# A change to a kernel

A Trainium2 kernel in raw Bass for eight cores. Each change is traced through the code before it is run; then its result is given, and at the end why.

## The inputs

From the reference program:

~~~python
D_MODEL = 1024
BATCH = 16
SEQ = 2048
DEPTH = 4
N_MIXERS = 3
D_FF = 4 * D_MODEL
N_GROUPS = 4
GROUP_DIM = D_MODEL // N_GROUPS
POOL_WINDOWS = (2, 4, 8, 16)
CONV_WIDTH = 31
CONV_PAD = CONV_WIDTH // 2
D_CONV = D_MODEL
NORM_EPS = 1e-6
LN_EPS = 1e-5
RES_SCALE = (2 * DEPTH) ** -0.5
kernel_name = 'hybrid_pool_conv_fourier_encoder'
def setup_inputs(seed: int = 0) -> dict:
    key = jax.random.key(seed)
    keys = iter(jax.random.split(key, 64))
    f32 = jnp.float32
    def dense(shape, fan_in, scale=1.0):
        return jax.random.normal(next(keys), shape, f32) * (scale * fan_in ** -0.5)
    def gain(n):
        return 1.0 + 0.02 * jax.random.normal(next(keys), (n,), f32)
    def bias(n):
        return 0.02 * jax.random.normal(next(keys), (n,), f32)
    inp = {'x': jax.random.normal(next(keys), (BATCH, SEQ, D_MODEL), f32)}
    def mlp_params(i):
        inp[f'l{i}_norm_mlp'] = gain(D_MODEL)
        inp[f'l{i}_mlp_up'] = dense((D_MODEL, D_FF), D_MODEL)
        inp[f'l{i}_mlp_down'] = dense((D_FF, D_MODEL), D_FF, RES_SCALE)
    def pool_params(i):
        inp[f'l{i}_norm_mix'] = gain(D_MODEL)
        inp[f'l{i}_pool_w_in'] = dense((D_MODEL, D_MODEL), D_MODEL)
        inp[f'l{i}_pool_w_group'] = dense((N_GROUPS, GROUP_DIM, GROUP_DIM), GROUP_DIM)
        inp[f'l{i}_pool_scale'] = gain(D_MODEL)
        inp[f'l{i}_pool_w_out'] = dense((D_MODEL, D_MODEL), D_MODEL, RES_SCALE)
        mlp_params(i)
    def conv_params(i):
        inp[f'l{i}_norm_mix'] = gain(D_MODEL)
        inp[f'l{i}_conv_w_in'] = dense((D_MODEL, 2 * D_CONV), D_MODEL)
        inp[f'l{i}_conv_dw'] = dense((CONV_WIDTH, D_CONV), CONV_WIDTH)
        inp[f'l{i}_conv_dw_bias'] = bias(D_CONV)
        inp[f'l{i}_conv_ln_g'] = gain(D_CONV)
        inp[f'l{i}_conv_ln_b'] = bias(D_CONV)
        inp[f'l{i}_conv_w_out'] = dense((D_CONV, D_MODEL), D_CONV, RES_SCALE)
        mlp_params(i)
    def fourier_params(i):
        inp[f'l{i}_norm_mix'] = gain(D_MODEL)
        inp[f'l{i}_fourier_w_in'] = dense((D_MODEL, D_MODEL), D_MODEL)
        inp[f'l{i}_fourier_w_out'] = dense((D_MODEL, D_MODEL), D_MODEL, RES_SCALE)
        mlp_params(i)
    pool_params(0)
    conv_params(1)
    fourier_params(2)
    pool_params(3)
    inp['final_norm'] = gain(D_MODEL)
    return inp
~~~

## The kernel

This version passes the check below. Parts that the changes do not touch are left out, as marked.

~~~python
import math
import numpy as np
import ml_dtypes
import concourse.bass as bass
import concourse.mybir as mybir
from concourse.bass_utils import run_bass_kernel_spmd
F32 = mybir.dt.float32
BF16 = mybir.dt.bfloat16
AF = mybir.ActivationFunctionType
ALU = mybir.AluOpType
POOL_WINDOWS = (2, 4, 8, 16)
CONV_W = 31
CONV_PAD = 15
NORM_EPS = 1e-6
LN_EPS = 1e-5
TT = 512
GRAN = 256
class Cfg:
    def __init__(self, S=2048, D=1024, FF=4096, NSEQ=2, kinds=("pool", "conv", "four", "pool"),
                 layer_ids=None, final=True, SL=512, arena_bytes=220160, dma_scratch=8192):
        self.S, self.D, self.FF, self.NSEQ = S, D, FF, NSEQ
        self.kinds = tuple(kinds)
        self.layer_ids = tuple(layer_ids) if layer_ids is not None else tuple(range(len(kinds)))
        self.final = final
        self.DC = D // 128
        self.GC = self.DC // 4
        self.DG = D // 4
        self.NT = S // TT
# ... lines 29 to 33 left out
def vec_layout(cfg):
    lay, off = {}, 0
    def put(name, n):
        nonlocal off
        lay[name] = off
        off += n
    DC = cfg.DC
    for kind, li in zip(cfg.kinds, cfg.layer_ids):
# ... lines 42 to 54 left out
    for kind, li in zip(cfg.kinds, cfg.layer_ids):
# ... lines 56 to 66 left out
def pack_vecs(cfg, inputs):
    lay, nv = vec_layout(cfg)
    DC = cfg.DC
    V = np.zeros((128, nv), np.float32)
    def colmajor(v):
        return np.asarray(v, np.float32).reshape(DC, 128).T
    for name, off in lay.items():
# ... lines 74 to 89 left out
def const_tables(cfg):
# ... lines 91 to 96 left out
    DG, GC, S, TC, NT = cfg.DG, cfg.GC, cfg.S, cfg.TC, cfg.NT
# ... lines 98 to 111 left out
    def trig(f, tt_, kk):
        return f(2.0 * np.pi * ((np.outer(tt_, kk) % S).astype(np.float64)) / S)
# ... lines 114 to 119 left out
    def chunks(x):
        return x.reshape(x.shape[0] // 128, 128, x.shape[1]).transpose(1, 0, 2).reshape(128, -1)
# ... lines 122 to 126 left out
class Prog:
    ENG = ("pe", "act", "dve", "pool", "sp")
    def __init__(self):
        self.ops = {e: [] for e in self.ENG}
        self.lastw = {}
        self.readers = {}
        self.chan_ops = {}
        self.gcache = {}
        self.seq = 0
# ... lines 136 to 145 left out
        off = ap.offset % pstep if pstep > 0 else ap.offset
# ... lines 147 to 163 left out
    def add(self, eng, build, reads=(), writes=(), chan=None, group=None):
        op = Op()
        op.eng, op.build, op.chan, op.group, op.signal = eng, build, chan, group, False
# ... lines 167 to 169 left out
        def dep(d):
            if d is None:
                return
            if d.chan is None and d.eng == "pe" and eng == "pe" and chan is None:
                return
            if chan is not None and d.chan == chan and d.group == group:
                return
            key = ("c", d.chan) if d.chan else ("e", d.eng)
            cur = deps.get(key)
            if cur is None or d.seq > cur.seq:
                deps[key] = d
# ... lines 181 to 238 left out
    def sem_keys(self):
        keys = [("e", e) for e in self.ENG if any(o.chan is None for o in self.ops[e])]
        keys += [("c", ch) for ch in self.chan_ops]
        return keys
# ... lines 243 to 248 left out
            def body(eng, ops=ops, e=e):
                for op in ops:
                    for key, val in op.waits:
                        eng.wait_ge(sems[key], val)
                    ins = op.build(eng)
                    if op.chan:
                        ins.then_inc(sems[("c", op.chan)], 16)
                    elif op.signal:
                        ins.then_inc(sems[("e", e)], 1)
                if e == "sp":
                    for key, val in final_waits:
                        eng.wait_ge(sems[key], val)
            getattr(block, attr[e])(body)
def al(x, a=GRAN):
    return (x + a - 1) // a * a
class Rot:
    def __init__(self, items):
        self.items = list(items)
        self.i = 0
    def next(self):
        v = self.items[self.i % len(self.items)]
        self.i += 1
        return v
class Builder:
    def __init__(self, cfg):
        self.cfg = cfg
        self.P = Prog()
        self.nc = bass.Bass("TRN2", target_bir_lowering=False, dynamic_dma_scratch_size=cfg.dma_scratch)
        self.out_final = []
    def mm(self, out, lhsT, rhs, start, stop):
        self.P.add("pe", lambda e: e.matmul(out, lhsT, rhs, start=start, stop=stop),
                   reads=[lhsT, rhs], writes=[out])
    def act(self, out, in_, func, bias=None, scale=None, eng="act"):
        reads = [in_]
        kw = {}
        if bias is not None:
            kw["bias"] = bias
            if not isinstance(bias, (int, float)):
                reads.append(bias)
        if scale is not None:
            kw["scale"] = scale
            if not isinstance(scale, (int, float)):
                reads.append(scale)
        self.P.add(eng, lambda e: e.activation(out, in_, func, **kw), reads=reads, writes=[out])
    def tt(self, out, in0, in1, op, eng="dve"):
        self.P.add(eng, lambda e: e.tensor_tensor(out, in0, in1, op), reads=[in0, in1], writes=[out])
    def ts(self, out, in0, s1, op0, s2=None, op1=None, eng="dve"):
        reads = [in0] + [s for s in (s1, s2) if s is not None and not isinstance(s, (int, float))]
        if op1 is None:
            self.P.add(eng, lambda e: e.tensor_scalar(out, in0, s1, None, op0), reads=reads, writes=[out])
        else:
            self.P.add(eng, lambda e: e.tensor_scalar(out, in0, s1, s2, op0, op1), reads=reads, writes=[out])
    def scan(self, out, in0, in1):
        self.P.add("dve", lambda e: e.tensor_tensor_scan(out, in0, in1, 0.0, ALU.add, ALU.subtract),
                   reads=[in0, in1], writes=[out])
    def stt(self, out, in0, scalar, in1, op0, op1, eng="dve"):
        reads = [in0, in1] + ([] if isinstance(scalar, (int, float)) else [scalar])
        self.P.add(eng, lambda e: e.scalar_tensor_tensor(out, in0, scalar, in1, op0, op1),
                   reads=reads, writes=[out])
    def copy(self, out, in_, eng="dve"):
        if eng == "act":
            self.act(out, in_, AF.Copy)
        else:
            self.P.add(eng, lambda e: e.tensor_copy(out, in_), reads=[in_], writes=[out])
    def recip(self, out, in_):
        self.P.add("dve", lambda e: e.reciprocal(out, in_), reads=[in_], writes=[out])
    def memset(self, ap, val, eng="dve"):
        self.P.add(eng, lambda e: e.memset(ap, val), writes=[ap])
    def dma(self, q, chan, group, out, in_, **kw):
        return self.P.add(q, lambda e: e.dma_start(out=out, in_=in_, **kw), reads=[in_], writes=[out],
                          chan=chan, group=group)
    def view(self, off, dtype, dims):
        esz = 2 if dtype == BF16 else 4
        n = 1
        for d in dims:
            n *= d
        nb = n * esz
        assert off % 4 == 0 and nb % 4 == 0, (off, nb)
        assert off + nb <= self.cfg.arena_bytes, ("arena overflow", off, nb, self.cfg.arena_bytes)
        ap = self.arena[:, off // 4:(off + nb) // 4]
        if dtype != F32:
            ap = ap.bitcast(dtype)
        if len(dims) == 2:
            ap = ap.rearrange("p (a b) -> p a b", a=dims[0])
        elif len(dims) == 3:
            ap = ap.rearrange("p (a b c) -> p a b c", a=dims[0], b=dims[1])
        return ap
    def slab_plan(self):
        cfg = self.cfg
        D, DC, FF, SL, S = cfg.D, cfg.DC, cfg.FF, cfg.SL, cfg.S
        W = self.wdram
# ... lines 340 to 342 left out
        def rows(ap):
            return ap.rearrange("(kc p) n -> p kc n", p=128)
# ... lines 345 to 395 left out
    def w_get(self, *key):
        self.w_issue()
        return self.w_map[(self.seq_i,) + key][1]
    def w_release(self, *key):
        slot, _v = self.w_map[(self.seq_i,) + key]
        self.w_free[slot] = True
        self.w_issue()
    def vcol(self, name, c, n=1):
        o = self.vlay[name] + c
        return self.VEC[:, o:o + n]
    class NormState:
        def __init__(self, gname, final=False, seq=0, late=False):
            self.gname, self.final, self.seq, self.late = gname, final, seq, late
            self.pending = []
            self.pooled = set()
            self.xsrc = {}
            self.rsrc = None
            self.deferred = []
            self.done = set()
            self.after = None
            self.dst = {}
            self.pool_tiles = [True] * 4
    def square_sum(self, n, j, c, pooled):
        sl = slice(j * TT, (j + 1) * TT)
        def dst(k):
            if n.late:
                return self.SQT[:, k, :]
            return n.scr[:, k, :] if n.final and j == 3 else self.H[:, k, sl]
# ... lines 424 to 427 left out
        if c == self.cfg.DC - 1:
            if pooled:
# ... lines 430 to 432 left out
                self.copy(hi, self.ACC, eng="pool")
                self.tt(lo, self.ACC, hi, ALU.subtract, eng="pool")
                n.pooled.add(j)
            n.pending.append(j)
    def pre_chunk(self, n, j, c, pooled=True):
        self.square_sum(n, j, c, pooled)
        if n.late:
            sl = slice(j * TT, (j + 1) * TT)
            self.act(self.H[:, c, sl], self.X[:, c, sl], AF.Copy, scale=self.vcol(n.gname, c))
    def emit_pre(self, n, j):
        for c in range(self.cfg.DC):
            self.pre_chunk(n, j, c, False)
    def flush_stats(self, n):
        cfg = self.cfg
        if not n.pending:
            return
        j = n.pending.pop(0)
        sl = slice(j * TT, (j + 1) * TT)
        bank = self.rotS.next()
        if j in n.pooled:
            self.mm(bank, self.ONES, self.HL[0], True, False)
            self.mm(bank, self.ONES, self.HL[1], False, True)
            self.hl_used = False
        else:
            for c in range(cfg.DC):
                if n.late:
                    sq = self.SQT[:, c, :]
                else:
                    sq = n.scr[:, c, :] if n.final and j == 3 else self.H[:, c, sl]
                self.mm(bank, self.ONES, sq, c == 0, c == cfg.DC - 1)
        r = self.RT[j] if n.late or n.final and j < 3 or n.rsrc and j < 2 else bank
        self.act(r, bank, AF.Ln, bias=self.vcol("eps", 0), scale=1.0 / cfg.D)
        self.act(r, r, AF.Exp, scale=-0.5)
        if n.late:
            n.done.add(j)
            return
        if n.final:
            tail = n.after is None and j == cfg.NT - 1
            o = n.dst[j]
            if j < cfg.NT - 1:
                shape = [128, cfg.DC, TT]
                self.tt(o, self.X[:, :, sl], r.unsqueeze(1).broadcast_to(shape), ALU.mult, eng="pool")
                self.tt(o, o, self.vcol(n.gname, 0, cfg.DC).unsqueeze(2).broadcast_to(shape), ALU.mult, eng="pool")
            for c in range(cfg.DC):
                if j == cfg.NT - 1:
                    self.stt(o[:, c, :], self.X[:, c, sl], self.vcol(n.gname, c), r, ALU.mult, ALU.mult)
                if tail and c % 2 == 1 or not tail and c == cfg.DC - 1:
                    c0 = c - 1 if tail else 0
                    self.out_final.append(self.dma(
                        "sp", f"out{j}", ("o", n.seq, j),
                        self.outT[n.seq][c0 * 128:(c + 1) * 128, sl].rearrange("(c p) t -> p c t", p=128),
                        o[:, c0:c + 1, :]))
            if n.after is not None:
                self.load_x_tile(n.seq + 1, j)
            n.done.add(j)
            return
        def scale(c):
            x = n.xsrc[j][:, c, :] if j in n.xsrc else self.X[:, c, sl]
            self.stt(self.H[:, c, sl], x, self.vcol(n.gname, c), r, ALU.mult, ALU.mult)
            if c == cfg.DC - 1:
                n.done.add(j)
        self.dveq += [(scale, c) for c in range(cfg.DC)]
    def fin_hook(self, six, j, dc):
        n = self.nxt
        a = n.after
        if six and (dc == 3 and j in (1, 2) or dc == 7 and j == 3):
            self.flush_stats(n)
            if a is not None and j == 2:
                a.xsrc[2] = n.dst[0]
                self.dma("sp", "xs", ("xs", n.seq), n.dst[0],
                         self.xT[n.seq + 1][:, 2 * TT:3 * TT].rearrange("(c p) t -> p c t", p=128))
        if a is not None:
            if dc == 7 and six and j >= 2:
                self.emit_pre(a, j - 2)
            if dc == 3 and not six and j >= 2:
                self.flush_stats(a)
                if j == 3:
                    self.emit_pre(a, 2)
        if dc == 7 and not six:
            if j == 3:
                self.dve_pop()
            if j == 3 and a is not None:
                a.xsrc[3] = self.w_map[(n.seq + 1, self.cfg.layer_ids[0], "x")][1][0]
                self.emit_pre(a, 3)
                n.dst[3] = a.xsrc[3]
            self.emit_pre(n, j)
    def dve_pop(self, k=None):
        while self.dveq and k != 0:
            f, c = self.dveq.pop(0)
            f(c)
            k = None if k is None else k - 1
    def flush_post(self, n):
        self.flush_stats(n)
        self.dve_pop()
    def flush_now(self):
        self.flush_post(self.cur)
    def load_x_tile(self, s, j):
        sl = slice(j * TT, (j + 1) * TT)
        self.dma("sp", f"xin{j}", ("x", s, j), self.X[:, :, sl],
                 self.xT[s][:, sl].rearrange("(c p) t -> p c t", p=128))
    def _ready(self, n, j, drain=True):
        if n is None:
            return
        if self.h_free:
            self.flush_stats(n)
            if drain:
                self.dve_pop()
            self.emit_pre(n, j)
        else:
            n.deferred.append(j)
    def x_ready(self, j):
        self._ready(self.nxt, j)
    def drain(self, n):
        if n is None:
            return
        assert self.h_free
        while n.deferred:
            self.flush_post(n)
            self.emit_pre(n, n.deferred.pop(0))
    def need_H(self, j):
        n = self.cur
        while j not in n.done:
            assert self.h_free
            if self.dveq:
                self.dve_pop()
            elif n.pending:
                self.flush_post(n)
            elif n.deferred:
                self.emit_pre(n, n.deferred.pop(0))
            else:
                raise AssertionError(("H tile never produced", j))
    def mlp(self, li, order):
        cfg = self.cfg
        DC, SL, NT = cfg.DC, cfg.SL, cfg.NT
        FCS = SL // 128
        nslab = cfg.FF // SL
        assert nslab >= 2
        flex = self.FLEX
        A = [self.view(flex + i * FCS * TT * 2, BF16, (FCS, TT)) for i in range(2)]
        toff = flex + 2 * FCS * TT * 2
        Tr = Rot([self.view(toff + i * TT * 4, F32, (TT,)) for i in range(3)])
        assert toff + 3 * TT * 4 <= self.RT_OFF and nslab == 8
        last = nslab - 2
        steps = [(s, j) for s in range(last) for j in order]
        steps += [(s, j) for j in range(NT) for s in (last, last + 1)]
        def up(i):
            s, j = steps[i]
            wu = self.w_get(li, s)[0]
            sl = slice(j * TT, (j + 1) * TT)
            a = A[i % 2]
            if s == 0:
                self.need_H(j)
            for fc in range(FCS):
                bank = self.rotU.next()
                for kc in range(DC):
                    self.mm(bank, wu[:, kc, fc * 128:(fc + 1) * 128], self.H[:, kc, sl], kc == 0, kc == DC - 1)
                t = Tr.next()
                self.stt(t, bank, 0.0, self.RT[j], ALU.max, ALU.mult)
                self.act(a[:, fc, :], t, AF.Square)
                self.dve_pop(1)
        def down(i):
            s, j = steps[i]
            wd = self.w_get(li, s)[1]
            sl = slice(j * TT, (j + 1) * TT)
            a = A[i % 2]
            for dc in range(DC):
                bank = self.rotD.next()
                for fc in range(FCS):
                    self.mm(bank, wd[:, fc, dc * 128:(dc + 1) * 128], a[:, fc, :], fc == 0, fc == FCS - 1)
                self.tt(self.X[:, dc, sl], self.X[:, dc, sl], bank, ALU.add)
                if dc % 2:
                    self.dve_pop(1)
                if s == nslab - 1 and self.nxt is not None and not self.nxt.final:
                    self.pre_chunk(self.nxt, j, dc, self.nxt.pool_tiles[j])
                if self.nxt is not None and self.nxt.final:
                    if s >= last:
                        self.fin_hook(s == last, j, dc)
                elif s == last and dc == 3 and self.nxt is not None:
                    self.flush_stats(self.nxt)
            if (s, j) == steps[i] and (i + 1 == len(steps) or all(t[0] != s for t in steps[i + 1:])):
                self.w_release(li, s)
        up(0)
        for i in range(len(steps)):
            if i + 1 < len(steps):
                up(i + 1)
            if i == 0 and self.cur.deferred:
                n = self.cur
                t = n.deferred.pop()
                self.flush_stats(n)
                for c in range(DC):
                    self.square_sum(n, t, c, True)
            down(i)
    def pool_layer(self, li):
        cfg = self.cfg
        DC, GC, DG, S, NT = cfg.DC, cfg.GC, cfg.DG, cfg.S, cfg.NT
        PL = 16
        L = PL + S + 8
        off = self.FLEX
        NU = 4
# ... lines 632 to 636 left out
        off = self.FLEX_END - L * 4 - DC * DG * 2
        T = self.view(off, F32, (L,))
        WGT = self.view(off, F32, (DC, DG)); off += L * 4
        WGS = self.view(off, BF16, (DC, DG)); off += DC * DG * 2
        assert off <= self.FLEX_END and self.FLEX + DC * S * 2 + NU * L * 4 <= self.FLEX_END - L * 4 - DC * DG * 2
        (win,) = self.w_get(li, "in")
        if self.fin is None:
            self.dma("sp", "wgt", (li, self.seq_i), WGT, self.wdram[f"l{li}_pool_w_gt"])
        eo = self.vlay["edges"]
        chunks = [g * GC + oc for g in range(3, -1, -1) for oc in range(GC)]
# ... lines 647 to 649 left out
        def stageA(i, tiles):
            ci = chunks[i]
            u = Ub[i % NU]
            for j in tiles:
                self.need_H(j)
                bank = self.rotA.next()
                for kc in range(DC):
                    self.mm(bank, win[:, kc, ci * 128:(ci + 1) * 128], self.H[:, kc, j * TT:(j + 1) * TT],
                            kc == 0, kc == DC - 1)
                self.act(u[:, PL + j * TT:PL + (j + 1) * TT], bank, AF.Copy)
        def stageB(i):
            ci = chunks[i]
# ... lines 662 to 677 left out
            el = self.VEC[:, eo + g * 16:eo + g * 16 + w].rearrange("p (a b) -> p a b", a=2)
            self.tt(ee, ee, el, ALU.mult)
            self.stt(Pm[:, ci, :], tw, 1.0 / w, u[:, PL:PL + S], ALU.mult, ALU.subtract)
        def compose(g):
            bs = []
            for mc in range(GC):
                for nh in range(2):
                    bank = self.rotA.next()
                    for kd in range(GC):
                        self.mm(bank, WGS[:, g * GC + kd, mc * 128:(mc + 1) * 128],
                                wout[:, g * GC + kd, nh * 512:(nh + 1) * 512], kd == 0, kd == GC - 1)
                    bs.append((mc, nh, bank))
            for mc, nh, bank in bs:
                self.act(wout[:, g * GC + mc, nh * 512:(nh + 1) * 512], bank, AF.Copy)
        first = self.seq_i == 0 and li == cfg.layer_ids[0]
        begun = {}
        if self.fin is not None:
            for j in range(NT - 1):
                for i in range(NU):
                    stageA(i, [j])
                if j < 2:
                    self.flush_stats(self.cur)
                    self.dve_pop()
                if j == 0:
                    self.dma("sp", "wgt", (li, self.seq_i), WGT, self.wdram[f"l{li}_pool_w_gt"])
                if j == 1:
                    self.flush_stats(self.fin)
                    self.fin = None
                    self.w_release(li, "x")
            begun = {i: NT - 1 for i in range(NU)}
        elif first:
            for j in range(NT - 1):
                for i in range(NU):
# ... lines 711 to 718 left out
        for i in range(DC):
            stageA(i, range(begun.get(i, 0), NT))
            if i == 0:
                for kc in range(DC):
                    self.act(WGS[:, kc, :], WGT[:, kc, :], AF.Copy, scale=self.vcol(f"l{li}_pool_scale", kc))
            stageB(i)
            if i == 5:
                (wout,) = self.w_get(li, "out")
            if i == 6:
                compose(3)
        for g in (2, 1, 0):
            compose(g)
        self.w_release(li, "in")
        ebanks = [self.rotA.next() for _ in range(6)]
        for n, ci in enumerate(chunks):
            for oc in range(6):
                self.mm(ebanks[oc], wout[:, ci, oc * 128:(oc + 1) * 128], Pm[:, ci, 0:TT], n == 0, n == DC - 1)
        for j in range(NT):
            sl = slice(j * TT, (j + 1) * TT)
            for oc in range(DC):
                if j == 0 and oc < 6:
                    bank = ebanks[oc]
                else:
                    bank = self.rotA.next()
                    for kc in range(DC):
                        self.mm(bank, wout[:, kc, oc * 128:(oc + 1) * 128], Pm[:, kc, sl], kc == 0, kc == DC - 1)
                self.tt(self.X[:, oc, sl], self.X[:, oc, sl], bank, ALU.add)
                if oc == DC - 1:
                    self.flush_stats(self.nxt)
                self.pre_chunk(self.nxt, j, oc)
        self.w_release(li, "out")
    def conv_layer(self, li):
        cfg = self.cfg
        DC, S, NT, D = cfg.DC, cfg.S, cfg.NT, cfg.D
        P8, NQ = 8, 5
        NG, TAU = D // 16, S // P8
        VW = TAU + 4
        base = self.H_OFF
        vp0 = base + DC * S * 2
        for i in range(NG // 2):
            assert base + (i + 1) * 2 * TAU * 4 <= vp0 + (2 * i + 2) * VW * 2
        VP = self.view(vp0, BF16, (NG, VW))
        CP = self.view(base, F32, (NG, TAU))
        r2 = al(vp0 + NG * VW * 2)
        off = r2
        VS = []
        for _i in range(2):
            VS.append(self.view(off, BF16, (P8, TAU))); off += S * 2
        SG = Rot([self.view(off + i * TT * 4, F32, (TT,)) for i in range(2)]); off += 2 * TT * 4
        WSEL = self.view(off, BF16, (NG * NQ, P8)); off += NG * NQ * P8 * 2
        TW = []
        NTW = 9
        for _i in range(NTW):
            TW.append(self.view(off, BF16, (2 * NQ, 16, P8))); off += 2 * NQ * 128 * 2
        SQP = []
        for _i in range(3):
            SQP.append(self.view(off, BF16, (2, 2, TAU))); off += 4 * TAU * 2
        assert off <= self.FLEX_END, (off, self.FLEX_END)
        off = r2
        ST = self.view(off, BF16, (DC, P8, TAU)); off += DC * S * 2
        SP2 = []
        for _i in range(8):
            SP2.append(self.view(off, BF16, (2, TAU))); off += 2 * TAU * 2
        MEAN = self.view(off, F32, (TAU,)); off += TAU * 4
        RSTD = self.view(off, F32, (TAU,)); off += TAU * 4
        MSQ = self.ACC[:, 0:TAU]
        assert off <= self.FLEX_END, (off, self.FLEX_END)
        self.memset(VP[:, :, 0:2], 0.0, eng="pool")
        self.memset(VP[:, :, VW - 2:VW], 0.0, eng="pool")
        self.dma("pool", "wx", (li, self.seq_i), WSEL, self.wdram[f"l{li}_conv_wsel"].rearrange(
            "p (a b) -> p a b", b=P8))
        wo0 = self.w_get(li, "in", 0), self.w_get(li, "in", 1)
        def build(i):
            self.tt(TW[i % NTW], self.MASK.rearrange("p (a b) -> p a b", a=16).unsqueeze(1)
                    .broadcast_to([128, 2 * NQ, 16, P8]),
                    WSEL[:, i * 2 * NQ:(i + 1) * 2 * NQ, :].unsqueeze(2).broadcast_to([128, 2 * NQ, 16, P8]),
                    ALU.mult, eng="pool" if i < NTW or i % 3 == 0 else "dve")
        def glu(c, tiles, pops=0):
            cs = slice((c % 4) * 128, (c % 4 + 1) * 128)
            wv, wgt = [w[:, :, cs] for w in wo0[c // 4]]
            v = VS[c % 2].rearrange("p s t -> p t s")
            for j in tiles:
                sl = slice(j * TT, (j + 1) * TT)
                self.need_H(j)
                bv = self.rotA.next()
                bg = self.rotA.next()
                for kc in range(DC):
                    self.mm(bg, wgt[:, kc, :], self.H[:, kc, sl], kc == 0, kc == DC - 1)
                for kc in range(DC):
                    self.mm(bv, wv[:, kc, :], self.H[:, kc, sl], kc == 0, kc == DC - 1)
                sg = SG.next()
                self.act(sg, bg, AF.Sigmoid)
                self.tt(v[:, j * 64:(j + 1) * 64, :], bv.rearrange("p (t s) -> p t s", s=P8),
                        sg.rearrange("p (t s) -> p t s", s=P8), ALU.mult)
                self.dve_pop(pops)
        def spread(c):
            for g in range(8):
                self.dma("sp", f"vp{c % 2}", (li, self.seq_i, c), VP[:, c * 8 + g, 2:2 + TAU],
                         VS[c % 2][16 * g:16 * g + 16, :, :])
        glu(0, [0, 1])
        self.flush_stats(self.cur)
        glu(0, [2], 2)
        glu(1, range(NT - 1), 2)
# ... lines 822 to 826 left out
        for c in range(2, DC):
# ... lines 828 to 832 left out
            if c % 4 == 3:
                self.w_release(li, "in", c // 4)
        (wout,) = self.w_get(li, "out")
        sbank = self.rotS.next()
        def stats(i):
            sq = SQP[i % 3]
            for h in range(2):
                self.mm(sbank, self.RONE, sq[:, h, :, :], i == 0 and h == 0, i == NG // 2 - 1 and h == 1)
        for i in range(NG // 2):
            bank = self.rotA.next()
            T = TW[i % NTW]
            for h in range(2):
                for q in range(NQ):
                    self.mm(bank[:, h * TAU:(h + 1) * TAU], T[:, h * NQ + q, :, :], VP[:, 2 * i + h, q:q + TAU],
                            q == 0, q == NQ - 1)
            if i + NTW < NG // 2:
                build(i + NTW)
            c2 = CP[:, 2 * i:2 * i + 2, :]
            self.tt(c2, bank.rearrange("p (a b) -> p a b", a=2),
                    self.vcol(f"l{li}_dwb", 2 * i, 2).unsqueeze(2).broadcast_to([128, 2, TAU]), ALU.add)
            self.copy(SQP[i % 3][:, :, 0, :], c2, eng="dve" if i % 4 == 3 else "act")
            self.act(SQP[i % 3][:, :, 1, :], c2, AF.Square)
            if i >= 2:
                stats(i - 2)
        stats(NG // 2 - 2)
        stats(NG // 2 - 1)
        self.ts(MEAN, sbank[:, 0:TAU], 1.0 / D, ALU.mult)
        self.tt(MSQ, MEAN, MEAN, ALU.mult)
        self.stt(RSTD, sbank[:, TAU:2 * TAU], 1.0 / D, MSQ, ALU.mult, ALU.subtract)
        self.act(RSTD, RSTD, AF.Ln, bias=self.vcol("eps", 1))
        self.act(RSTD, RSTD, AF.Exp, scale=-0.5)
        mb = MEAN.unsqueeze(1).broadcast_to([128, 2, TAU])
        rb = RSTD.unsqueeze(1).broadcast_to([128, 2, TAU])
        ebanks = [self.rotA.next() for _ in range(6)] + [self.rotS.next() for _ in range(2)]
        on_pool = range(2, NG // 2, 3)
        for i in on_pool:
            c2 = CP[:, 2 * i:2 * i + 2, :]
            self.tt(c2, c2, mb, ALU.subtract, eng="pool")
            self.tt(c2, c2, rb, ALU.mult, eng="pool")
        for i in range(NG // 2):
            c2 = CP[:, 2 * i:2 * i + 2, :]
            if i not in on_pool:
                self.tt(c2, c2, mb, ALU.subtract)
                self.tt(c2, c2, rb, ALU.mult)
            for h in range(2):
                g = 2 * i + h
                self.act(SP2[i % 8][:, h, :], c2[:, h, :], AF.Silu, bias=self.vcol(f"l{li}_lnb", g),
                         scale=self.vcol(f"l{li}_lng", g))
                c, gg = divmod(g, 8)
                self.dma("sp", f"sp{c % 2}", (li, self.seq_i, c), ST[16 * gg:16 * gg + 16, c, :, :],
                         SP2[i % 8][:, h, :])
            if i % 4 == 3:
                c = i // 4
                for oc in range(DC):
                    self.mm(ebanks[oc], wout[:, c, oc * 128:(oc + 1) * 128], ST[:, c, :, 0:64], c == 0, c == DC - 1)
        for j in range(NT):
            sl = slice(j * TT, (j + 1) * TT)
            for oc in range(DC):
                if j == 0:
                    bank = ebanks[oc]
                else:
                    bank = self.rotA.next()
                    for kc in range(DC):
                        self.mm(bank, wout[:, kc, oc * 128:(oc + 1) * 128], ST[:, kc, :, j * 64:(j + 1) * 64],
                                kc == 0, kc == DC - 1)
                x = self.X[:, oc, sl].rearrange("p (t s) -> p t s", s=P8)
                self.tt(x, x, bank.rearrange("p (s t) -> p t s", s=P8), ALU.add)
                if oc == DC - 1:
                    self.flush_stats(self.nxt)
                self.pre_chunk(self.nxt, j, oc)
        self.w_release(li, "out")
    def four_layer(self, li):
        cfg = self.cfg
        DC, GC, DG, S, NT, D = cfg.DC, cfg.GC, cfg.DG, cfg.S, cfg.NT, cfg.D
        assert GC == 2 and DG == 256 and S == 2048 and D == 1024
        NCOL = DG + 2
        off = self.FLEX
        WAB = self.view(off, BF16, (DC, 4, NCOL))
        QT = self.view(off, BF16, (4, 1026)); off = al(off + DC * 4 * NCOL * 2)
        AB = self.view(off, BF16, (17, 512)); off += 17 * 512 * 2
        A9 = self.view(off, BF16, (9, 128)); off = al(off + 9 * 128 * 2)
        PT = self.view(off, BF16, (5, 1026))
        HEb = [self.view(off + i * 2052, BF16, (1026,)) for i in range(2)]
        HOb = [self.view(off + 4104 + i * 2052, BF16, (1026,)) for i in range(2)]
        off = al(off + 5 * 1026 * 2)
        TB = self.view(off, BF16, (5 * 514 + 12 * 512,))
        CE = TB[:, 0:5 * 514].rearrange("p (a b) -> p a b", a=5)
        CO, SE, SO = [TB[:, 5 * 514 + i * 2048:5 * 514 + (i + 1) * 2048].rearrange("p (a b) -> p a b", a=4)
                      for i in range(3)]
        off = al(off + (5 * 514 + 12 * 512) * 2)
        W9 = self.view(off, BF16, (D,)); off += D * 2
        HX = self.view(off, BF16, (DC, 128)); off += DC * 128 * 2
        assert off <= self.FLEX_END, (off, self.FLEX_END)
        Hc = [self.view(self.H_OFF + kc * S * 2, BF16, (4, 512)) for kc in range(DC)]
        Hf = [self.H[:, kc, :] for kc in range(DC)]
        (wt,) = self.w_get(li, "in")
        (wout,) = self.w_get(li, "out")
        WS = wt
        self.dma("sp", "tab", (li, self.seq_i), TB, self.dtab)
        self.dma("pool", "wx", (li, self.seq_i), W9, self.wdram[f"l{li}_fourier_w_out_x"])
        self.memset(HX, 0.0)
        n = 0
        def evac(out, in_, scale=None):
            nonlocal n
            if n % 2 == 0:
                if scale is None:
                    self.copy(out, in_, eng="act")
                else:
                    self.act(out, in_, AF.Copy, scale=scale)
            elif scale is None:
                self.copy(out, in_, eng="dve")
            else:
                self.ts(out, in_, scale, ALU.mult)
            n += 1
        def compose(dc):
            for g in range(4):
                bank = self.rotA.next()
                for kc in range(GC):
                    self.mm(bank[:, 0:NCOL], wt[:, g * GC + kc, dc * 128:(dc + 1) * 128], self.CSC[:, kc, :],
                            kc == 0, kc == GC - 1)
                self.copy(WAB[:, dc, g, :], bank[:, 0:NCOL], eng="act")
        for j in range(NT - 1):
            self.need_H(j)
# ... lines 956 to 961 left out
        self.tt(HX[:, :, 0], hb, hd, ALU.add)
        self.tt(hd, hb, hd, ALU.subtract)
        self.tt(hb, ha, hc_, ALU.subtract)
        self.tt(ha, ha, hc_, ALU.add)
        self.memset(hc_, 0.0)
        def folds(kc):
            h = Hf[kc]
            he, ho, hc = HEb[kc % 2], HOb[kc % 2], Hc[kc]
            self.tt(he[:, 1:1024], h[:, 1:1024], h[:, 2047:1024:-1], ALU.add)
            self.tt(ho[:, 1:1024], h[:, 1:1024], h[:, 2047:1024:-1], ALU.subtract)
            self.tt(hc[:, 0, 1:512], he[:, 1:512], he[:, 1023:512:-1], ALU.add)
            self.tt(hc[:, 1, 1:512], he[:, 1:512], he[:, 1023:512:-1], ALU.subtract)
            self.tt(hc[:, 2, 1:512], ho[:, 1:512], ho[:, 1023:512:-1], ALU.subtract)
            self.tt(hc[:, 3, 1:512], ho[:, 1:512], ho[:, 1023:512:-1], ALU.add)
        def lhs(u, kc):
            if u == 16:
                return HX[:, kc, :]
            return Hc[kc][:, u // 4, (u % 4) * 128:(u % 4 + 1) * 128]
        def rhs(u, kc):
            o = 0 if (u < 8 or u == 16) else 128
            return WAB[:, kc, :, o:o + 128]
        first = [0, 4, 8, 12, 1, 5, 9, 13]
        banks = [self.rotA.next() for _ in range(6)] + [self.rotS.next() for _ in range(2)]
        for kc in range(DC):
            folds(kc)
            for b, u in zip(banks, first):
                self.mm(b, lhs(u, kc), rhs(u, kc), kc == 0, kc == DC - 1)
        for b, u in zip(banks, first):
            evac(AB[:, u, :], b)
        for u in range(17):
            if u in first:
                continue
            b = self.rotA.next()
            for kc in range(DC):
                self.mm(b, lhs(u, kc), rhs(u, kc), kc == 0, kc == DC - 1)
# ... lines 997 to 1005 left out
        UE, UO, VE, VO = (0, 1, 2, 3, 16), (4, 5, 6, 7), (8, 9, 10, 11), (12, 13, 14, 15)
        def ce_l(g, i):
            return AB[:, UE[i], g * 128:(g + 1) * 128] if g < 4 else A9[:, i, :]
        def co_l(g, i):
            return AB[:, UO[i], g * 128:(g + 1) * 128] if g < 4 else A9[:, 5 + i, :]
# ... lines 1011 to 1038 left out
        def we(g, oc):
            return WS[:, g, oc * 128:(oc + 1) * 128] if g < 4 else W9[:, oc * 128:(oc + 1) * 128]
        for oc in range(DC):
# ... lines 1042 to 1047 left out
        def hcopy(t, c):
            sl = slice(t * TT, (t + 1) * TT)
            self.act(self.H[:, c, sl], self.X[:, c, sl], AF.Copy, scale=self.vcol(n.gname, c))
        def square(t, c):
            self.square_sum(n, t, c, True)
        for half in range(2):
            sl = slice(1 + 512 * half, 513 + 512 * half)
            ta, tb = ((0, 3), (1, 2))[half]
            for oc in range(DC):
# ... lines 1057 to 1070 left out
                else:
                    x, p = self.X[:, oc, 1025:1536], slice(510, None, -1)
                self.tt(x, x, Eb[:, p], ALU.add)
                if both:
                    self.stt(x, Ob[:, p], -2.0, x, ALU.mult, ALU.add)
                else:
                    self.tt(x, x, Ob[:, p], ALU.subtract)
                if half == 1:
                    if oc == 2:
                        self.flush_stats(n)
                        for c in range(DC):
                            square(3, c)
# ... lines 1083 to 1085 left out
                    if oc == 7:
                        self.flush_stats(n)
                hcopy(ta, oc)
                if half == 0 or oc >= 6:
# ... lines 1090 to 1093 left out
    def finish(self, s):
        cfg = self.cfg
        if not cfg.final:
            self.out_final.append(self.dma("sp", "out0", ("o", s), self.outT[s].rearrange("(c p) t -> p c t", p=128),
                                           self.X))
            return
        if self.cur.after is None:
            self.flush_stats(self.cur)
        else:
            self.fin = self.cur
    def build(self):
        cfg = self.cfg
        nc = self.nc
        DC, S, D = cfg.DC, cfg.S, cfg.D
        lay, nv = vec_layout(cfg)
        self.vlay = lay
        xT = nc.dram_tensor("xT", [cfg.NSEQ, D, S], F32, kind="ExternalInput").ap()
        vecs = nc.dram_tensor("vecs", [128, nv], F32, kind="ExternalInput").ap()
        cmat = nc.dram_tensor("cmat", [128, 384], BF16, kind="ExternalInput").ap()
        has_four = "four" in cfg.kinds
        if has_four:
            dftc = nc.dram_tensor("dftc", [128, cfg.GC, cfg.DG + 2], BF16, kind="ExternalInput").ap()
            self.dtab = nc.dram_tensor("dtab", [128, 5 * 514 + 12 * 512], BF16, kind="ExternalInput").ap()
        self.xT = xT
        self.wdram = {}
        for name, shape in weight_names(cfg):
            self.wdram[name] = nc.dram_tensor(name, list(shape), F32, kind="ExternalInput").ap()
        self.outT = nc.dram_tensor("outT", [cfg.NSEQ, D, S], F32, kind="ExternalOutput").ap()
        off = 0
# ... lines 1123 to 1134 left out
        with nc.allow_low_precision("bf16 matmul operands, fp32 accumulation"), \
                nc.sbuf_tensor("arena", [128, cfg.arena_bytes // 4], F32) as arena, \
                nc.psum_tensor("ps", [128, 8, TT], F32) as ps:
            self.arena = arena
            def flexview(off_, dtype, dims):
                return real_view(off_, dtype, dims)
            so = self.SM_OFF
            self.VEC = self.view(so, F32, (nv,)); so += nvb
            CM = self.view(so, BF16, (384,)); so += 768
            self.ONES = CM[:, 0:128]
            self.MASK = CM[:, 128:256]
            self.RONE = CM[:, 256:384]
            if has_four:
                self.CSC = self.view(so, BF16, (cfg.GC, cfg.DG + 2)); so += cfg.GC * (cfg.DG + 2) * 2
            self.ACC = self.view(so, F32, (TT,)); so += TT * 4
            hl = self.view(so, BF16, (2, TT)); so += TT * 4
            self.HL = (hl[:, 0, :], hl[:, 1, :])
            self.hl_used = False
            assert so <= cfg.arena_bytes
            self.X = self.view(self.X_OFF, F32, (DC, S))
            self.H = self.view(self.H_OFF, BF16, (DC, S))
            banks = [ps[:, i, :] for i in range(8)]
            self.banks = banks
            self.rotS = Rot(banks[0:2])
            self.rotA = Rot(banks[2:8])
            self.dveq = []
            self.rotU = Rot(banks[2:5])
            self.rotD = Rot(banks[5:8])
            self.dma("sp", "c0", "c", self.VEC, vecs)
            self.dma("sp", "c0", "c", CM, cmat)
            if has_four:
                self.dma("sp", "c0", "c", self.CSC, dftc)
            self.h_free = True
            self.RT_OFF = self.FLEX + 14336
            self.RT = [self.view(self.RT_OFF + i * TT * 4, F32, (TT,)) for i in range(cfg.NT)]
            self.SQT = self.view(self.RT_OFF + cfg.NT * TT * 4, BF16, (DC, TT))
            ooff = self.RT_OFF + cfg.NT * TT * 4 + DC * TT * 2
            self.W_SLOTS = [self.W_OFF, self.W_OFF + self.W_SLOT, ooff, ooff + self.W_SLOT]
            ooff += 2 * self.W_SLOT
            self.O = [self.view(o, F32, (DC, TT)) for o in (ooff, ooff, self.W_SLOTS[2], self.W_SLOTS[3])]
            assert ooff + DC * TT * 4 <= self.FLEX_END, (ooff, self.FLEX, self.FLEX_END, nv, self.SM_OFF)
            self.plan = self.slab_plan()
            self.w_issued = 0
            NS = Builder.NormState
            norms = []
            for s in range(cfg.NSEQ):
                row = []
                for kind, li in zip(cfg.kinds, cfg.layer_ids):
                    row.append(NS(f"l{li}_norm_mix", seq=s))
                    row.append(NS(f"l{li}_norm_mlp", seq=s, late=True))
                if cfg.final:
# ... lines 1186 to 1201 left out
            self.fin = None
            self.cur = self.nxt = None
            for s in range(cfg.NSEQ):
                self.seq_i = s
                row = norms[s]
                if s == 0 or not cfg.final:
                    for j in range(cfg.NT):
                        self.load_x_tile(s, j)
                        self._ready(row[0], j)
                k = 0
                for kind, li in zip(cfg.kinds, cfg.layer_ids):
                    self.cur, self.nxt = row[k], row[k + 1]
                    if kind == "pool":
                        self.pool_layer(li)
                    elif kind == "conv":
                        self.conv_layer(li)
                    else:
                        self.four_layer(li)
                    k += 1
                    self.cur, self.nxt = row[k], row[k + 1]
                    self.mlp(li, (0, 3, 1, 2) if kind == "four" else tuple(range(cfg.NT)))
                    k += 1
                self.cur, self.nxt = row[k], None
                self.finish(s)
            assert self.w_issued == len(self.plan)
            P = self.P
# ... lines 1228 to 1234 left out
            with contextlib.ExitStack() as es:
                sems = {}
                for k in keys:
                    sems[k] = es.enter_context(nc.semaphore(f"s_{k[0]}_{k[1]}"))
# ... lines 1239 to 1241 left out
_KINDS = ("pool", "conv", "four", "pool")
def make_in_maps(cfg, inputs, x_shards):
# ... lines 1244 to 1255 left out
    for kind, li in zip(cfg.kinds, cfg.layer_ids):
# ... lines 1257 to 1274 left out
        DG = cfg.DG
# ... lines 1276 to 1290 left out
def kernel(**inputs):
    x = np.asarray(inputs["x"], np.float32)
    B, S, D = x.shape
# ... lines 1294 to 1304 left out
~~~

## The check

Each version is built for the chip and then run in the instruction-level simulator with its race detector on. The run must end, and the outputs must be finite and agree with the reference within bounds. A version can fail by a data race, a semaphore race, a deadlock, NaN or inf, wrong values, a read of memory that it has not written, or a refusal by the build. The simulator fills memory that was never written with NaN and refuses most reads of bytes that still belong to an earlier tile.

## Change 1, to the kernel above

~~~diff
--- before.py
+++ after.py
@@ -521,6 +521,10 @@
             f, c = self.dveq.pop(0)
             f(c)
             k = None if k is None else k - 1
+    def act_pop(self):
+        if self.actq:
+            f, j, c = self.actq.pop(0)
+            f(j, c)
     def flush_post(self, n):
         self.flush_stats(n)
         self.dve_pop()
@@ -557,6 +561,8 @@
                 self.dve_pop()
             elif n.pending:
                 self.flush_post(n)
+            elif self.actq:
+                self.act_pop()
             elif n.deferred:
                 self.emit_pre(n, n.deferred.pop(0))
             else:
@@ -590,6 +596,7 @@
                 self.stt(t, bank, 0.0, self.RT[j], ALU.max, ALU.mult)
                 self.act(a[:, fc, :], t, AF.Square)
                 self.dve_pop(1)
+                self.act_pop()
         def down(i):
             s, j = steps[i]
             wd = self.w_get(li, s)[1]
@@ -600,6 +607,7 @@
                 for fc in range(FCS):
                     self.mm(bank, wd[:, fc, dc * 128:(dc + 1) * 128], a[:, fc, :], fc == 0, fc == FCS - 1)
                 self.tt(self.X[:, dc, sl], self.X[:, dc, sl], bank, ALU.add)
+                self.act_pop()
                 if dc % 2:
                     self.dve_pop(1)
                 if s == nslab - 1 and self.nxt is not None and not self.nxt.final:
@@ -778,7 +786,7 @@
         ST = self.view(off, BF16, (DC, P8, TAU)); off += DC * S * 2
         SP2 = []
         for _i in range(8):
-            SP2.append(self.view(off, BF16, (2, TAU))); off += 2 * TAU * 2
+            SP2.append(self.view(off, BF16, (4, TAU // 2))); off += 2 * TAU * 2
         MEAN = self.view(off, F32, (TAU,)); off += TAU * 4
         RSTD = self.view(off, F32, (TAU,)); off += TAU * 4
         MSQ = self.ACC[:, 0:TAU]
@@ -861,46 +869,76 @@
         self.stt(RSTD, sbank[:, TAU:2 * TAU], 1.0 / D, MSQ, ALU.mult, ALU.subtract)
         self.act(RSTD, RSTD, AF.Ln, bias=self.vcol("eps", 1))
         self.act(RSTD, RSTD, AF.Exp, scale=-0.5)
-        mb = MEAN.unsqueeze(1).broadcast_to([128, 2, TAU])
-        rb = RSTD.unsqueeze(1).broadcast_to([128, 2, TAU])
-        ebanks = [self.rotA.next() for _ in range(6)] + [self.rotS.next() for _ in range(2)]
-        on_pool = range(2, NG // 2, 3)
-        for i in on_pool:
-            c2 = CP[:, 2 * i:2 * i + 2, :]
-            self.tt(c2, c2, mb, ALU.subtract, eng="pool")
-            self.tt(c2, c2, rb, ALU.mult, eng="pool")
-        for i in range(NG // 2):
-            c2 = CP[:, 2 * i:2 * i + 2, :]
-            if i not in on_pool:
-                self.tt(c2, c2, mb, ALU.subtract)
-                self.tt(c2, c2, rb, ALU.mult)
-            for h in range(2):
-                g = 2 * i + h
-                self.act(SP2[i % 8][:, h, :], c2[:, h, :], AF.Silu, bias=self.vcol(f"l{li}_lnb", g),
+        HT = TAU // 2
+        NQD = NG // 4
+        n = self.nxt
+        mb, rb = [[v[:, h * HT:(h + 1) * HT].unsqueeze(1).broadcast_to([128, 4, HT]) for h in range(2)]
+                  for v in (MEAN, RSTD)]
+        def quad(h, k):
+            return CP[:, 4 * k:4 * k + 4, h * HT:(h + 1) * HT]
+        def sub(h, k):
+            self.tt(quad(h, k), quad(h, k), mb[h], ALU.subtract)
+        def mul(h, k):
+            self.tt(quad(h, k), quad(h, k), rb[h], ALU.mult)
+        def silu(h, k):
+            buf = SP2[(h * NQD + k) % 8]
+            for m in range(4):
+                g = 4 * k + m
+                self.act(buf[:, m, :], quad(h, k)[:, m, :], AF.Silu, bias=self.vcol(f"l{li}_lnb", g),
                          scale=self.vcol(f"l{li}_lng", g))
                 c, gg = divmod(g, 8)
-                self.dma("sp", f"sp{c % 2}", (li, self.seq_i, c), ST[16 * gg:16 * gg + 16, c, :, :],
-                         SP2[i % 8][:, h, :])
-            if i % 4 == 3:
-                c = i // 4
-                for oc in range(DC):
-                    self.mm(ebanks[oc], wout[:, c, oc * 128:(oc + 1) * 128], ST[:, c, :, 0:64], c == 0, c == DC - 1)
-        for j in range(NT):
-            sl = slice(j * TT, (j + 1) * TT)
+                self.dma("sp", f"sp{c % 2}", (li, self.seq_i, h, c),
+                         ST[16 * gg:16 * gg + 16, c, :, h * HT:(h + 1) * HT], buf[:, m, :])
+        def banks8():
+            return [self.rotA.next() for _ in range(6)] + [self.rotS.next() for _ in range(2)]
+        def part(banks, j, c):
             for oc in range(DC):
-                if j == 0:
-                    bank = ebanks[oc]
-                else:
-                    bank = self.rotA.next()
-                    for kc in range(DC):
-                        self.mm(bank, wout[:, kc, oc * 128:(oc + 1) * 128], ST[:, kc, :, j * 64:(j + 1) * 64],
-                                kc == 0, kc == DC - 1)
-                x = self.X[:, oc, sl].rearrange("p (t s) -> p t s", s=P8)
-                self.tt(x, x, bank.rearrange("p (s t) -> p t s", s=P8), ALU.add)
-                if oc == DC - 1:
-                    self.flush_stats(self.nxt)
-                self.pre_chunk(self.nxt, j, oc)
+                self.mm(banks[oc], wout[:, c, oc * 128:(oc + 1) * 128], ST[:, c, :, j * 64:(j + 1) * 64],
+                        c == 0, c == DC - 1)
+        def residual(j, oc, bank):
+            x = self.X[:, oc, j * TT:(j + 1) * TT].rearrange("p (t s) -> p t s", s=P8)
+            self.tt(x, x, bank.rearrange("p (s t) -> p t s", s=P8), ALU.add)
+        def whole(j, oc):
+            bank = self.rotA.next()
+            for kc in range(DC):
+                self.mm(bank, wout[:, kc, oc * 128:(oc + 1) * 128], ST[:, kc, :, j * 64:(j + 1) * 64],
+                        kc == 0, kc == DC - 1)
+            residual(j, oc, bank)
+        eb = banks8()
+        sub(0, 0)
+        sub(0, 1)
+        for k in range(NQD):
+            if k > 1:
+                sub(0, k)
+            mul(0, k)
+            silu(0, k)
+            if k % 2:
+                part(eb, 0, k // 2)
+        for k in range(NQD):
+            if k >= NQD - DC:
+                residual(0, k - NQD + DC, eb[k - NQD + DC])
+            sub(1, k)
+            mul(1, k)
+            silu(1, k)
+        for oc in range(DC):
+            whole(1, oc)
+            self.pre_chunk(n, 0, oc)
+        eb = banks8()
+        for c in range(DC):
+            part(eb, 2, c)
+        for oc in range(DC):
+            residual(2, oc, eb[oc])
+        for oc in range(DC):
+            whole(3, oc)
+            if oc == DC - 1:
+                self.flush_stats(n)
+            self.pre_chunk(n, 1, oc)
         self.w_release(li, "out")
+        def later(j, c):
+            if c == DC - 1:
+                self.flush_stats(n)
+            self.pre_chunk(n, j, c)
+        self.actq = [(later, j, c) for j in (2, 3) for c in range(DC)]
     def four_layer(self, li):
         cfg = self.cfg
         DC, GC, DG, S, NT, D = cfg.DC, cfg.GC, cfg.DG, cfg.S, cfg.NT, cfg.D
@@ -1158,6 +1196,7 @@
             self.rotS = Rot(banks[0:2])
             self.rotA = Rot(banks[2:8])
             self.dveq = []
+            self.actq = []
             self.rotU = Rot(banks[2:5])
             self.rotD = Rot(banks[5:8])
             self.dma("sp", "c0", "c", self.VEC, vecs)
~~~

### Trace

1. Hunks in order.
   - New `act_pop`: takes one `(f, j, c)` from `actq`.
   - `need_H`: new branch on `actq`, between `pending` and `deferred`.
   - `up`: one `act_pop` per `fc`.
   - `down`: one `act_pop` per `dc`, after the residual add.
   - conv `SP2`: 8 buffers, shape (2, 256) becomes (4, 128), same bytes.
   - conv tail: time halves `h`, quads of four groups, new DMA group key with `h`, banks held for tiles 0 and 2, tiles 2 and 3 of the norm put into `actq`. Touches CP, SP2, ST, X, H, SQT, ACC, HL, RT and all eight PSUM banks.
   - `build`: `self.actq = []`.

2. Coverage of the normalisation. NG = 64, TAU = 256, HT = 128, NQD = 16. For h=0, `sub(0,0)` and `sub(0,1)` come first; the loop adds `sub(0,k)` only for `k > 1`, so k=0 has sub, mul, silu; k=1 the same; k=15 has its own sub. Each quad is subtracted once. For h=1 every k does sub, mul, silu. Quad k covers groups 4k to 4k+3, the last being 60 to 63. Halves are columns 0:128 and 128:256, with `mb[h]` cut to the same columns. The in-place tensor_tensor has shape [128,4,128] on both sides, both operands in SBUF, legal on DVE. Closed.

3. Does `ST` hold what a `part` reads? Tile 0 reads `ST[:, c, :, 0:64]`, inside h=0. `part(eb, 0, k // 2)` runs at k=1 with c=0, after groups 0 to 7; `divmod(g, 8)` gives c=0, gg 0..7, all 128 partitions. At k=15, c=7 follows groups 56 to 63. Tile 1 reads 64:128, also h=0. Tiles 2 and 3 read 128:192 and 192:256, from h=1, whose 16 quads are all emitted before `whole(1, 0)`. The DMA copies buf[:, m, :], 128x128 elements, into 16x8x128, equal counts on both sides and the same element order as the former 16x8x256 from 128x256. Closed.

4. Could the SP2 rotation overwrite a buffer in use? Index is `(h * NQD + k) % 8`: k=0 uses 0, k=8 reuses 0, h=1 k=0 gives 16 % 8 = 0, last used by h=0 k=8. Reuse is 8 quads back, which is four values of c, so the reader's group is closed. `act` declares the write and the DMA declares the read, so the reuse passes through `add`. Each `buf[:, m, :]` is 256 bytes, one GRAN.

5. Could a semaphore count be met by the wrong DMA? Channel is `sp{c % 2}`, group `(li, seq, h, c)`. On sp0 the sequence is (0,0),(0,2),(0,4),(0,6),(1,0)... with eight contiguous DMAs each. The Trainium skill's DMA page warns that two DMAs in flight on one semaphore may fill each other's count. `dep` skips only when `d.group == group`; the `h` in the key keeps the two halves from being treated as one open group. Without it the h=1 DMAs for c=0 would reopen a finished group. How groups on a channel are chained lies in left-out lines of `add`; the new sequence has the form c then c+2 as before, each key unique and contiguous. Nothing printed opens a hole.
   The half-rows of ST are 256 bytes with ST starting at the 256-aligned `r2`, so h=0 and h=1 occupy separate granules, and every DMA of one group covers the same granules on other partitions.

6. PSUM. The first `banks8` takes all eight banks. The statistics bank was a rotS bank; its readers MEAN and RSTD precede the first `part` in program order and are declared reads. From there to k=15 of h=1 no other bank is requested: silu, sub and mul use none. `residual(0, k - 8, eb[k - 8])` runs for k=8..15, oc=0..7, all eight emptied before `whole(1,0)`.
   `whole(1, oc)` rotates six banks, each read by its residual. The second `banks8` follows; `part(eb, 2, c)` starts each bank at c=0 and stops at c=7, one open group per bank, so no start flag clears another's bits. All eight are read by `residual(2, oc)` before `whole(3, 0)`. The first `flush_stats(n)` asks rotS only at `whole(3,7)`, after those reads. Closed.

7. May `pre_chunk(n, 0, oc)` write H while CP is live? CP starts at H_OFF and H[:, c, tile j] covers CP group 4c+j. SQT and RT may lie on later CP groups too. The first `pre_chunk` is emitted after `silu(1, 15)`, the last reader of CP, and writes carry declared dependencies. ST is still read by tiles 1 to 3, as the earlier code also did while calling `pre_chunk` for tile 0, and SQT at FLEX+22528 to FLEX+30720 keeps its place. FLEX itself is in left-out lines, but `r2` is 66048 bytes past H_OFF, and H takes 32768; with FLEX directly after H, ST begins at FLEX+33280, beyond SQT. The weight slots from FLEX+30720 would overlap ST, so their loads matter: the release of `out` still follows the last ST read in `whole(3, 7)`, and no added line calls `w_get` or `w_issue` sooner. X tile 0 was finished by k=15.

8. HL and ACC. Tile 0's c=7 fills HL, pending [0]. Tile 1's c=0..6 use ACC only; at oc=7 `flush_stats(n)` consumes HL, writes RT[0], done {0}; then tile 1 fills HL, pending [1]. MSQ aliases ACC, but its last read is the RSTD stt, earlier. The inside of the pooled sum is left out.

9. The queue in `mlp`. 16 entries. `up(0)`: `need_H(0)` is satisfied; four pops run tile 2, c=0..3. These restart ACC, while HL still holds tile 1: separate storage. `up(1)`: `need_H(1)` finds pending [1], flushes, RT[1] written before its stt reads it; pops run tile 2, c=4..7. At c=7 `flush_stats` finds nothing pending, then HL is filled, pending [2]. `down(0)`: eight pops run tile 3, c=0..7; at c=7 tile 2 is flushed first, RT[2] and done 2, then HL takes tile 3. `up(2)`: done. `up(3)`: pending [3] is flushed. H tile 3 chunks were all emitted. Queue empty.

10. Does a deferred chunk read X after the MLP changed it? `down(0)` adds only to tile 0; tile 2 is changed at `down(2)` and tile 3 at `down(3)`, both after the pops. `n` is captured in conv as `self.nxt`, which is `self.cur` in the MLP, so `need_H` and `later` act on the same object. Stat banks are 0 and 1, while up uses 2..4 and down 5..7. SQT starts past RT, clear of A and Tr, which end by `RT_OFF`.

11. Other layers. After pool and fourier layers `actq` is empty, so `act_pop` does nothing. The pool engine loses its conv normalisation, with no wait left for it since waits come from `add`. The dve_pop calls remain.

12. Weighing. No failing step appears. The riskiest new access is the deferred read of X tiles 2 and 3 with the reuse of ACC and HL inside the MLP; it is closed by `later` flushing at `c == DC - 1` and by the 4+4+8 pops ending before `down(2)`. What remains is the unseen bookkeeping of `add` and `square_sum`. The forecast is a pass.

Verdict before the run: it passes the check (chance of passing: 90 in 100).

### Result

The version failed with a semaphore race.

~~~text
SemaphoreRace: SP (I-46396) increments semaphore 121:s_c_sp0 from 128 to 144 and is not ordered after PE (I-4192)'s wait for it >= 128, which can be met by SP (I-46363) (incremented it to 16), SP (I-46365) (incremented it to 32), SP (I-46367) (incremented it to 48), SP (I-46369) (incremented it to 64), SP (I-46371) (incremented it to 80), SP (I-46373) (incremented it to 96), SP (I-46375) (incremented it to 112), SP (I-46377) (incremented it to 128) and also by SP (I-46365) (incremented it to 32), SP (I-46367) (incremented it to 48), SP (I-46369) (incremented it to 64), SP (I-46371) (incremented it to 80), SP (I-46373) (incremented it to 96), SP (I-46375) (incremented it to 112), SP (I-46377) (incremented it to 128) and this update: on hardware the wait may pass after either.
~~~

## Trying a fix

PE (I-4192) waits for `s_c_sp0` to reach 128: the eight DMAs of h=0, c=0, I-46363 to I-46377. I-46396 raises it from 128 to 144, so it is the first DMA of c=2. Before the change, c=2 began at i=8 and reused `SP2[0]`, so ACT first waited for c=0's DMAs, and SP waited for ACT. Now a quad holds four groups: c=2 begins at k=4, and `SP2[(h * NQD + k) % 8]` gives it the untouched buffer 4. Its increment is ordered neither after the wait nor after the counted increments. A repair must tie c+2 to c on both channels, and, while the halves share channels, h=1 to h=0. Rotating over four quads restores the old distance of sixteen groups without another semaphore; channels `c % 4` would add two.

~~~diff
--- before.py
+++ after.py
@@ -882,5 +882,5 @@
             self.tt(quad(h, k), quad(h, k), rb[h], ALU.mult)
         def silu(h, k):
-            buf = SP2[(h * NQD + k) % 8]
+            buf = SP2[(h * NQD + k) % 4]
             for m in range(4):
                 g = 4 * k + m
~~~

Quad 4 now rewrites buffer 0, so ACT waits for c=0 on sp0 before c=2's DMAs can start; quad 6 does the same for c=1 and c=3 on sp1. At h=1, quads 0 and 2 follow c=6 and c=7. All dependencies still point backwards, and the allocation is unchanged, so neither deadlock nor overflow is added. The remaining risk is a fault in the MLP queue that the race hid, or in the left-out wait bookkeeping. Chance of passing: 88 in 100.

The patched version passed the check.

The pass confirms that rotating over four quads removes the race, and with it the order from h=0 to h=1 holds in the simulator; the patched version was not run on a chip. It cures the fault. That ACT's wait for one DMA of a group covers the whole group rests on left-out lines; the pass agrees with it. It gives up half the staging depth: `SP2` still allocates eight buffers, four now idle. "A repair must tie c+2 to c" is too strong: the `c % 4` channels it names would leave c=2 free of c=0.

## Why change 1 failed

The deciding rule: an increment that a `>=` wait did not count, and that can also meet it in place of a counted one, must be ordered after the wait or after the increments it counted. The Trainium skill's DMA page gives the reason: DMAs in flight on one semaphore can fill each other's count. By that page a chip is exposed too, since PE could read stale partitions of `ST` (not run). Buffer reuse at the distance of two values of c gave the order before.

The trace in hindsight. Step 5 went wrong. It cited the shared-semaphore warning, then accepted "the new sequence has the form c then c+2 as before" and closed on "Nothing printed opens a hole". It assumed that distinct, contiguous group keys order the increments. In the printed part of `dep` a group key only tells what to skip; it makes no DMA wait for the preceding group.

Step 4 held the decisive number, "four values of c", but used it only for overwriting buffers. Set against the two channels of `c % 2`, it shows that reuse now comes two values of c too late.

Step 12 therefore ranked the deferred X reads as the riskiest access, although the broken order lay in the DMA channels. The counts in steps 2, 6 and 9 hold on a recount.

To carry over. When a change alters the reuse of staging buffers while DMA groups share semaphores, check that the first DMA of the next group on each semaphore is still ordered, for example through buffer reuse, after the landing of the earlier group or after each wait that counts it.
